# A change to a kernel

A Trainium2 kernel in raw Bass. Each change is traced through the code before it is run; then its result is given, and at the end why.

## The inputs

From the reference program:

~~~python
D_MODEL = 1024
BATCH = 1
SEQ = 512
DEPTH = 1
D_MIX = D_MODEL
D_REC = D_MIX // 2
D_ATT = D_MIX - D_REC
N_LRU_BLOCKS = 8
LRU_BLOCK = D_REC // N_LRU_BLOCKS
LRU_C = 8.0
CONV_WIDTH = 4
HEAD_DIM = 64
N_HEADS = D_ATT // HEAD_DIM
DILATED_PATTERNS = ((128, 1), (512, 4), (2048, 16))
ROPE_THETA = 10000.0
NORM_EPS = 1e-6
NEG_INF = -1e30
D_IN_PROJ = 2 * D_REC + 4 * D_ATT
SPLIT_IDX = (D_REC, 2 * D_REC, 2 * D_REC + D_ATT, 2 * D_REC + 2 * D_ATT, 2 * D_REC + 3 * D_ATT)
GRID_W = 64
CTX_LEN = 256
N_BRANCH = 3
BRANCH_WIDTH = D_MODEL // 2
POOL_WINDOWS = (2, 4, 8, 16)
POOL_GROUPS = len(POOL_WINDOWS)
POOL_GROUP_DIM = BRANCH_WIDTH // POOL_GROUPS
DIFF_HEAD_DIM = 64
DIFF_HEADS = BRANCH_WIDTH // (2 * DIFF_HEAD_DIM)
DIFF_V_DIM = 2 * DIFF_HEAD_DIM
DIFF_QK_WIDTH = DIFF_HEADS * 2 * DIFF_HEAD_DIM
DIFF_V_WIDTH = DIFF_HEADS * DIFF_V_DIM
ROPE_AXIS_FREQS = DIFF_HEAD_DIM // 4
Q_BLOCK = 128
RWKV_HEAD = 64
RWKV_HEADS = BRANCH_WIDTH // RWKV_HEAD
DECAY_LORA = 64
def setup_inputs(seed=0):
    out = dict(first_inputs(seed))
    for name, value in second_inputs(seed + 1).items():
        if name != "x":
            out[name + "_2"] = value
    return out
def setup_inputs(seed=0):
    import zlib
    import numpy as np
    out = dict(_drawn_inputs(seed))
    spreads = {}
    factors = {'conv_b': 3.531,
     'b_rg_a': 8.0,
     'b_rg_x': 8.0,
     'norm1_g_2': 4.24,
     'norm2_g_2': 3.234,
     'pool_scale_2': 3.405,
     'q_norm_g_2': 8.0,
     'k_norm_g_2': 8.0,
     'lambda_qk_2': 4.548,
     'subln_g_2': 27.596,
     'decay_w2_2': 6.55,
     'aaa_a0_2': 2.711,
     'aaa_a2_2': 3.628,
     'k_k_2': 22.417,
     'k_a_2': 3.399,
     'gn_w_2': 43.028,
     'gn_b_2': 64.0}
    for name, (base, spread) in spreads.items():
        noise = np.random.default_rng([zlib.crc32(name.encode()), seed]).standard_normal(out[name].shape)
        drawn = base * np.exp(spread * noise) if base else spread * noise
        out[name] = jnp.asarray(drawn.astype(out[name].dtype))
    for name, factor in factors.items():
        out[name] = (out[name] * factor).astype(out[name].dtype)
    return out
~~~

## The kernel

This version passes the check below. Parts that the changes do not touch are left out, as marked.

~~~python
import math
from contextlib import ExitStack
import numpy as np
import concourse.bass as bass
from concourse import mybir
F = mybir.dt.float32
I32 = mybir.dt.int32
U32 = mybir.dt.uint32
ALU = mybir.AluOpType
ACT = mybir.ActivationFunctionType
AX = mybir.AxisListType.X
D = 1024
S = 512
CTX = 256
NP = 16
NO = 8
NB = NP + NO
ROUND = 12582912.0
KAPPA = math.exp(-0.5)
EPS = 1e-6
# ... lines 21 to 27 stand in the diff
    ("k_a", 4), ("r_k", 4), ("pscale", 4), ("b_mod", 16), ("npre", 8),
]
COLS = {}
_o = 0
# ... lines 32 to 35 left out
CONST_SPEC = [
    ("ident", 128), ("ones", 128), ("blk64", 128), ("perm1", 128), ("perm2", 128), ("tri", 128),
    ("selp", 36), ("invf", 1), ("sgn", 1), ("iota32", 32), ("grp32", 32), ("iota128", 128), ("ind", 32), ("pick", 3),
# ... lines 39 to 47 left out
CONSTS, NCONST = offsets(CONST_SPEC)
# ... lines 49 to 60 left out
    def up(self, *name):
        self.n += 16
        self.at[name] = self.n
        return self.sem, 16
    def __getitem__(self, name):
        return self.sem, self.at.get(name if isinstance(name, tuple) else (name,), 0)
class Line:
# ... lines 68 to 72 left out
    def wait_ge(self, *tokens):
        for sem, value in tokens:
            if value > self.seen.get(id(sem), 0):
                self.seen[id(sem)] = value
                self.e.wait_ge(sem, value)
    def then_inc(self, *name):
        if not self.chain:
            self.ins.then_inc(self.sem, 1)
            self.n += 1
        assert self.dry or self.at[name] == self.n, name
        assert not self.dry or name not in self.at, name
        self.at[name] = self.n
        return self
    def mark(self, *name):
        self.at[name] = self.n
    def last(self):
        return self.sem, self.n
# ... lines 90 to 97 left out
            ins.then_inc(self.sem, 1)
            self.n += 1
        self.ins = ins
        return self
# ... lines 102 to 110 stand in the diff
    def ts(self, out, a, s1, s2, op0, op1=None):
        self.begins()
        if s2 is None:
            return self.ends(self.e.tensor_scalar(out, a, s1, None, op0))
        return self.ends(self.e.tensor_scalar(out, a, s1, s2, op0, op1))
# ... lines 116 to 118 left out
    def cp(self, out, a):
        self.begins()
        return self.ends(self.e.tensor_copy(out, a))
# ... lines 122 to 124 left out
    def zero(self, out, value=0.0):
        self.begins()
        return self.ends(self.e.memset(out, value))
# ... lines 128 to 190 left out
    def get(self, w, dt=None, **dims):
        a = self.t[:, self.top:self.top + w]
        self.top += w
        assert self.top <= self.n, (self.top, self.n)
        if dt is not None:
            a = a.bitcast(dt)
        if dims:
            names = " ".join(dims)
            a = a.rearrange(f"p ({names}) -> p {names}", **dims)
        return a
def bc(ap, n):
    return ap.unsqueeze(2).broadcast_to([128, ap.shape[1], n])
def bm(ap, n):
    return ap.unsqueeze(1).broadcast_to([128, n, ap.shape[1]])
# ... lines 205 to 219 left out
        self.before = {c: order[n - len(bufs)] for n, c in enumerate(order) if n >= len(bufs)}
# ... lines 221 to 238 left out
def build(nc, T_):
    def internal(name, shape, dt=F):
        return nc.dram_tensor(name, shape, dt, kind="Internal").ap()
    mods1 = internal("mods1", (3072,))
    mods2 = internal("mods2", (2, 6144))
    xd = internal("xd", (128, 4096))
# ... lines 245 to 257 stand in the diff
        PSUM = ctx.enter_context(nc.psum_tensor("psum", [128, 8, 512], F))
        def sem(n):
            return ctx.enter_context(nc.semaphore(n))
        T, V, A, G, Y = Line(sem("s_pe"), False), Line(sem("s_dve"), True), Line(sem("s_act"), True), \
            Line(sem("s_pool"), True), Line(sem("s_sp"), False)
        ps = Psum(PSUM)
        counts = []
        def dma(name):
            counts.append(Count(sem("d_" + name)))
            return counts[-1]
# ... lines 268 to 275 stand in the diff
        d_xgo, d_yoo = [dma("xgo0"), dma("xgo1")], [dma("yoo0"), dma("yoo1")]
        d_sp, d_kr, d_gw = [dma(f"sp{i}") for i in range(3)], [dma("kr0"), dma("kr1")], [dma(f"gw{i}") for i in range(3)]
        d_b4 = [dma("b40"), dma("b41")]
        d_gs, d_gl = dma("gs"), [dma(f"gl{i}") for i in range(8)]
        d_y12, d_out = [dma(f"y12_{i}") for i in range(4)], dma("out")
        ar = Arena(A_, NCOL)
# ... lines 282 to 284 left out
        cs, lamc, iov, iovn = ar.get(256, k=8, v=32), ar.get(1), ar.get(16, I32), ar.get(1, I32)
        C = {n: cst[:, a:b] for n, (a, b) in CONSTS.items()}
        P = {n: par[:, a:b] for n, (a, b) in COLS.items()}
        ident, ones = C["ident"], C["ones"]
# ... lines 289 to 301 left out
        VN, GB = [ar.get(2048, t=4, s=512) for _ in range(2)]
# ... lines 303 to 307 left out
        posb, ang, rk, ru = tm[0].bitcast(I32), tm[1], tm[2], tm[3]
# ... lines 309 to 313 left out
        G1, np_, gsc, shc, n1, gs1, sh1, sq2 = [dead.get(1024) for _ in range(8)]
# ... lines 315 to 317 left out
        ar.top = base + 2048
# ... lines 319 to 335 left out
        ar.top = mark2
# ... lines 337 to 347 left out
        ar.top = mark4
        GW, GBi, B2 = W2.rearrange("p (m s) -> p m s", m=4), A2.rearrange("p (m s) -> p m s", m=4), R
        def place(first, w, **dims):
            for r in (*first, ar):
# ... lines 352 to 388 left out
        b01_top = mark2 + 10240 + SMALL + 8192
        assert b01_top >= mark4
        ar.top = b01_top
# ... lines 392 to 394 left out
        br = [early, B01[:, 1], B2]
        ar.top = mark2 + 10240
        GP, GM = [ar.get(32, t=4, e=8) for _ in range(2)]
        GI, TIx = [ar.get(32, U32, t=4, e=8) for _ in range(2)]
        TV = ar.get(32, t=4, e=8)
        EQ, LE, IN, RK, Q_, QP, DM = [ar.get(128, t=4, e=32) for _ in range(7)]
# ... lines 401 to 413 stand in the diff
        sq3 = n2
        WRT = ar.get(288, k=8, e=36)
        assert ar.top <= mk_top
        ar.top = mark2 + 2048
        ht3 = [ar.get(1024) for _ in range(4)]
        tt_ = [ar.get(512) for _ in range(2)]
        ar.top = mark2 + 8192
        YO = [ar.get(1024) for _ in range(2)]
        ar.top = keep
# ... lines 423 to 426 left out
        ar.top = mark2
        XG = [ar.get(1024) for _ in range(2)]
# ... lines 429 to 431 left out
        rowC = ar.get(1024)
# ... lines 433 to 437 left out
        WE = Stream(ebufs, [dma(f"we{i}") for i in range(8)], used(NP))
        WO = Stream(ebufs[0:6], [dma(f"wo{i}") for i in range(6)], used(NO))
        y12 = [[ebufs[i // 2][:, 1024 * (2 * (i % 2) + j):1024 * (2 * (i % 2) + j + 1)] for j in range(2)] for i in range(4)]
# ... lines 441 to 445 left out
        def load(c):
            if c in W.before:
                Y.wait_ge(T["w", W.before[c]])
            Y.dma(W.buf(c), T_["w"][c], W.count(c).up("w", c))
# ... lines 450 to 458 left out
        def modulation_columns(j):
            T.wait_ge(A["mr", j], d_cst["cst"], *ps.take(ALL8, "mc", j))
            row, b = mrow[j % 3], ps["mc", j]
            for m in range(4):
                T.mm(b[:, m:m + 1], row[:, m * 128:(m + 1) * 128], C["pick"][:, 0:1], True, True)
# ... lines 464 to 471 left out
        def turn8_act(name, n, dst, i):
            A.wait_ge(T[name, n, 0])
            A.act(dst[:, 0:4, c4(i)], q4(ps[name, n, 0]), ACT.Copy).then_inc(name, n, 0)
            ps.free(A.last(), name, n, 0)
        def turn8_dve(name, n, dst, i):
            V.wait_ge(T[name, n, 1])
            V.cp(dst[:, 4:8, c4(i)], q4(ps[name, n, 1])).then_inc(name, n, 1)
            ps.free(V.last(), name, n, 1)
        def pre_sync():
            Y.dma(par, T_["params"], d_par.up("par"))
            Y.dma(cst, T_["consts"], d_cst.up("cst"))
            Y.dma(bias[0:18, :], T_["bias"], d_bias.up("bias"))
# ... lines 484 to 488 left out
        def pre_tensor():
# ... lines 490 to 494 left out
            for i in range(4):
                T.wait_ge(V["n1", i])
# ... lines 497 to 500 left out
        def pre_scalar():
# ... lines 502 to 515 left out
            A.act(small1[:, 12:16], small1[:, 0:4], ACT.Sqrt, bias=eps[:, 0:1], scale=1.0 / D).then_inc("sq1")
# ... lines 517 to 526 left out
        def pre_vector():
# ... lines 528 to 534 left out
            V.zero(eps[:, 2:3], value=0.0).then_inc("eps")
# ... lines 536 to 542 left out
            for i in range(4):
                V.ts(ht1[i], X[:, i, :], small1[:, 24 + i:25 + i], None, ALU.mult).then_inc("n1", i)
# ... lines 545 to 562 left out
        def proj1_tensor():
            def rotate(c, m):
                yield
                T.wait_ge(V["raw1", c, m], *ps.take(ALL8, "rot1", c, m))
                T.mm(ps["rot1", c, m], C["perm1"], tm[m % 2], True, True).then_inc("rot1", c, m)
# ... lines 568 to 601 left out
        def proj1_vector():
            def rotate(c, m):
# ... lines 604 to 606 left out
                V.cp(raw, b).then_inc("raw1", c, m)
# ... lines 608 to 674 left out
        def ada_gpsimd(j):
            dst = mods1[j * 512:(j + 1) * 512].unsqueeze(0) if j < 6 else mods2[:, (j - 6) * 512:(j - 5) * 512]
# ... lines 677 to 844 left out
        def att_vector():
            def gated(i):
                V.wait_ge(T["yt", i])
                V.cp(YBT[:, :, c4(i)], q4(ps["yt", i])).then_inc("ybt", i)
# ... lines 849 to 881 left out
        def out1_sync():
# ... lines 883 to 885 left out
            Y.wait_ge(T["pv1", 31], V["yb", 3], V["yan"], A["yr", 3], *mods_stored(15))
# ... lines 887 to 922 left out
        def out1_scalar():
            def rms(x, n):
                A.act(sq2, x, ACT.Square, accum_out=nst[:, n:n + 1])
                A.act(nst[:, 16 + n:17 + n], nst[:, n:n + 1], ACT.Sqrt, bias=eps[:, 0:1], scale=1.0 / D).then_inc("nst", n)
            A.wait_ge(T["yt", 3], V["ybt", 3])
            for i in range(4):
# ... lines 929 to 939 left out
                if i in (1, 2):
                    A.wait_ge(d_n1["n1"])
# ... lines 942 to 947 left out
        def out1_vector():
# ... lines 949 to 956 left out
            V.wait_ge(d_g1["np"])
            V.tt(G1, G1, np_, ALU.mult)
            for i in range(4):
# ... lines 960 to 963 left out
                V.cp(mx[:, 512:1024], ps["mix", i, 1]).then_inc("mix", i)
# ... lines 965 to 969 left out
                if i == 0:
                    V.wait_ge(d_n1["n1"], d_n3["gs1"])
# ... lines 972 to 999 left out
        def proj2_tensor():
            def pooled(m):
                yield
                T.wait_ge(V["pool", m], d_tb["sub"], *ps.take(ALL8, "pw", m))
                T.mm(ps["pw", m], PW[:, m, :], pt[(m + 1) % 2][:, 0:512], True, True).then_inc("pw", m)
            def normed(n, m):
# ... lines 1006 to 1008 left out
                T.mm(ps["bs", n, m][:, 0:w], C["blk64"], sq_of[n](m), True, True).then_inc("bs", n, m)
                if n != "kc":
                    yield
                    T.wait_ge(V["nrm", n, m], *ps.take(ALL8, "rot2", n, m))
                    T.mm(ps["rot2", n, m], C["perm2"], raw_of[n](m), True, True).then_inc("rot2", n, m)
# ... lines 1014 to 1063 left out
        def proj2_vector():
            def pooled(m):
# ... lines 1066 to 1069 left out
                src, step, n, j = u, 1, 528, 0
                while step < w:
                    dst = pt[j % 2]
                    n2_ = n - step
                    V.tt(dst[:, 0:n2_], src[:, 0:n2_], src[:, step:step + n2_], ALU.add)
                    src, n, step, j = dst, n2_, step * 2, j + 1
                o, dst = 8 - w // 2, pt[j % 2]
                V.wait_ge(d_tb["sub"])
                V.tt(dst[:, 0:512], src[:, o:o + 512], RP["cnt"][:, m * 512:(m + 1) * 512], ALU.mult)
                V.tt(dst[:, 0:512], dst[:, 0:512], u[:, 8:520], ALU.subtract).then_inc("pool", m)
# ... lines 1080 to 1101 left out
            V.zero(PP).then_inc("pz")
# ... lines 1103 to 1123 left out
        def diff_tensor():
            def out(i):
                T.wait_ge(V["yd", i], *ps.take(XBANK, "tb", i))
                for q in range(4):
                    T.tr(ps["tb", i][:, c4(q)], ATN[i % 2][:, c4(q)], ident)
                T.then_inc("tb", i)
# ... lines 1130 to 1155 left out
        def diff_scalar():
            A.wait_ge(T["end2"], V["end2"], d_br["b0"])
            for x in range(NX + 3):
# ... lines 1159 to 1173 left out
                if 0 <= x - 3 < NX and IT2[x - 3][1] == 3:
# ... lines 1175 to 1177 left out
                    if i > 0:
                        A.wait_ge(V["yd", i - 1])
                    if i > 1:
                        A.wait_ge(T["tb", i - 2])
# ... lines 1182 to 1185 left out
                    A.act(st2[:, 36:40], st2[:, 32:36], ACT.Sqrt, bias=eps[:, 0:1], scale=1.0 / 128).then_inc("yd", i)
            A.mark("end3")
        def diff_vector():
            def out(i):
                V.wait_ge(T["tb", i])
                V.cp(B1[:, :, c4(i)], q4(ps["tb", i])).then_inc("b1", i)
                ps.free(V.last(), "tb", i)
            for x in range(NX + 3):
# ... lines 1194 to 1212 left out
                if 0 <= x - 3 < NX and IT2[x - 3][1] == 3:
# ... lines 1214 to 1216 left out
                    V.wait_ge(A["yd", i])
                    V.rec(st2[:, 40:44], st2[:, 36:40])
                    V.tt(y4, y4, bc(st2[:, 40:44], 128), ALU.mult)
                    V.stt(y, y, LAM1, SUB, ALU.mult, ALU.mult).then_inc("yd", i)
# ... lines 1221 to 1226 left out
        def gate_load(i):
            n, m, h_ = i // 16, i // 2 % 8, i % 2
            if i > 2:
                Y.wait_ge(T["gw", i - 3])
            src = T_["w"][34 + 2 * n + m // 4, :, 1024 * (m % 4) + 512 * h_:1024 * (m % 4) + 512 * h_ + 512]
            Y.dma(GP3[i % 3].rearrange("p k n -> p (k n)"), src, d_gw[i % 3].up(i))
        def proj3_sync():
            for c in (30, 31, 32, 33):
                load(c)
            Y.wait_ge(*end3())
# ... lines 1237 to 1242 left out
        def proj3_tensor():
# ... lines 1244 to 1251 left out
            def keys(m):
                for hf, (o, n) in enumerate(((0, 512), (512, 256))):
                    T.wait_ge(A["kq", m], *ps.take(ALL8, "kb", m, hf))
                    T.mm(ps["kb", m, hf][:, 0:n], C["blk64"], kt[m % 2][:, o:o + n], True, True).then_inc("kb", m, hf)
# ... lines 1256 to 1322 left out
        def proj3_vector():
# ... lines 1324 to 1340 left out
            for c, m, fi in TILES3:
# ... lines 1342 to 1357 left out
                for dst, o, n in ((dl, 258, 512), (dc, 1, 256)):
                    if dst is not None:
                        V.ts(dst, pr[:, o:o + n], m01[:, fi:fi + 1], None, ALU.mult)
                        V.stt(dst, pr[:, o - 1:o - 1 + n], P["mu0"][:, fi:fi + 1], dst, ALU.mult, ALU.add)
                        V.stt(dst, pr[:, o + 1:o + 1 + n], P["mu1"][:, fi:fi + 1], dst, ALU.mult, ALU.add)
# ... lines 1363 to 1369 left out
        end4 = lambda: (T["end4"], V["end4"], A["end4"], d_rw["masks"])
        def rec_order():
            def slot(n):
                inv = ["g1", "g2", "kn", "ti", "x1", "u1", "x2", "u2", "x3", "u3", "x4", "u4", "x5", "u5"] if n < 6 else []
# ... lines 1374 to 1422 left out
        h8 = lambda a: a.rearrange("p (h n) -> p h n", h=8)
        m4 = lambda a: a.rearrange("p (m n) -> p m n", m=4)
        lat = lambda d, n: recs[d].order[n] >= 2
# ... lines 1426 to 1432 stand in the diff
                        gate_load(i)
                Y.wait_ge(A["gt", *GJ[j]])
                Y.dma(gd[j], GO, d_gs.up("gs", j))
# ... lines 1436 to 1461 left out
        def finish_vector(d, n, c, q_, st, y_done):
# ... lines 1463 to 1477 left out
            V.wait_ge(d_gn["gn_b_2"])
# ... lines 1479 to 1489 left out
        def rec_tensor(step, d, n, h_, fin):
# ... lines 1491 to 1498 left out
            elif step in ("g1", "g2"):
# ... lines 1500 to 1605 left out
        def rec_scalar(step, d, n, h_, fin):
# ... lines 1607 to 1641 left out
            elif step in ("a", "s"):
                nm, dst = (("x0", B.X0), ("sa", B.SA))[step == "s"]
# ... lines 1644 to 1665 left out
        def rec_gpsimd():
            G.wait_ge(*end4())
            for d in range(2):
# ... lines 1669 to 1671 left out
                G.zero(recs[d].MP[0]).then_inc("z", d)
# ... lines 1673 to 1675 left out
            for n in range(1, 6):
                for d in range(2):
# ... lines 1678 to 1680 left out
                    for t in range(3):
                        if t or lat(d, n):
                            src, o = kd[t].rearrange("p (m s) -> p m s", m=4), 128 * c - (256 if t == 0 else 0)
# ... lines 1684 to 1689 left out
        def rec_vector(step, d, n, h_, fin):
            B, c = recs[d], recs[d].order[n]
            GB, GK, AR, TT = B.GB[n % 2], B.GK[n % 2], B.AR[n % 2], B.TT[n % 2]
# ... lines 1693 to 1725 left out
            elif step in ("g1", "g2"):
                nm, dst = (("b", GB), ("k", GK))[step == "g2"]
# ... lines 1728 to 1771 left out
            elif step == "a":
                if (n, h_) == (0, 0):
                    V.wait_ge(G["z", d])
                    V.zero(B.MP[0]).then_inc("mp", d, 0)
# ... lines 1776 to 1797 left out
        def merge_sync():
            def gate(j):
                Y.dma(gt[j % 8], gd[j], d_gl[j % 8].up(j))
            Y.wait_ge(*rend(0), d_gs["gs", 23])
            for j in range(8):
                gate(j)
            Y.wait_ge(*rend(1))
            Y.dma(B01[:, 1].rearrange("p m s -> p (m s)"), brd[1], d_re1.up("b1"))
            for j in range(8, 24):
                Y.wait_ge(V["mg", *GJ[j - 8]])
                gate(j)
                if j == 9:
                    Y.wait_ge(T["br", 0, 7])
# ... lines 1811 to 1815 left out
        def merge_gpsimd():
            G.wait_ge(T["lu", 0, 5, 5], V["tu", 0, 5])
            G.dma(early.rearrange("p m s -> p (m s)"), brd[0], d_re0.up("b0"))
            for c in (40, 41):
# ... lines 1820 to 1822 left out
                G.dma(W.buf(c), T_["w"][c], d_b4[c - 40].up("w"))
            G.dma(X.rearrange("p t d -> p (t d)"), xd, d_xb.up("x"))
            G.wait_ge(T["br0"], V["br0"], A["br0"])
            G.dma(rowA, mods2[0, 2048:3072].partition_broadcast(128), d_rt.up("rowA"))
            G.dma(gs2, mods2[0, 4096:5120].partition_broadcast(128), d_rt.up("gs"))
            G.dma(sh2, mods2[0, 3072:4096].partition_broadcast(128), d_rt.up("sh"))
            G.dma(n2, T_["norm2_g_2"].partition_broadcast(128), d_rt.up("n2"))
            G.dma(WRT, T_["w_router"].rearrange("(k p) e -> p k e", p=128), d_rt.up("wr"))
            G.dma(TOK, T_["tok"], d_rt.up("tok"))
        def merge_tensor(last):
            for n, m in GJ:
                cb = 40 + n
                T.wait_ge(d_b4[n]["w"] if n < 2 else W.landed(cb), *ps.take(BRBANK, "br", n, m))
                if m == 0:
                    T.wait_ge(*([d_re0["b0"]], [d_re1["b1"]], [A["b2", c] for c in (2, 3, 4, 5)])[n])
                for k in range(4):
                    T.mm(ps["br", n, m], wq(cb)[:, k, c4(m)], br[n][:, k, :], k == 0, k == 3)
                T.then_inc("br", n, m)
# ... lines 1841 to 1855 left out
        def merge_vector(last):
            V.wait_ge(*rend(0), *rend(1))
            for j, (n, m) in enumerate(GJ):
                if (n, m) == (2, 0):
                    V.mark("br0")
                    V.wait_ge(T["br0"], A["br0"])
                    V.zero(onesr, value=1.0)
                    V.zero(GP, value=-3.0e38)
# ... lines 1864 to 1870 stand in the diff
                if n == 0:
                    V.tt(MG[:, m, :], gg, ps["br", n, m], ALU.mult)
                    ps.free(V.last(), "br", n, m)
                else:
                    V.tt(gg, gg, ps["br", n, m], ALU.mult)
                    ps.free(V.last(), "br", n, m)
                    V.tt(MG[:, m, :], MG[:, m, :], gg, ALU.add)
                V.then_inc("mg", n, m)
                for g in last:
                    next(g, None)
        at_row = lambda i, j: rowC[:, 512 * j + 128 * i:512 * j + 128 * i + 128]
        in_pair = lambda i, j: (Q_, QP)[j].rearrange("p t e -> p (t e)")[:, NP * i:NP * i + NP]
        in_over = lambda i, j: (Q_, QP)[j].rearrange("p t e -> p (t e)")[:, NO * i:NO * i + NO]
        SIX, RANK, SLOT = (0, 1, 2, 3, 4, 5), (6,), (7,)
        def route_tensor():
            def out(i, hf):
                T.wait_ge(W.landed(43 + hf), *ps.take(SIX, "ow", i, hf))
                for k in range(8):
                    T.mm(ps["ow", i, hf], MG[:, k, c4(i)], wk(43 + hf)[:, k, :], k == 0, k == 7)
                T.then_inc("ow", i, hf)
# ... lines 1891 to 1897 left out
            def rank(i):
                T.wait_ge(V["in", i], *ps.take(RANK, "rank", i))
                T.mm(ps["rank", i][:, 0:32], C["tri"], IN[:, i, :], True, False)
                T.mm(ps["rank", i][:, 0:32], ones, SUM[:, i, :], False, True).then_inc("rank", i)
            def slots(i):
                for j in range(2):
                    T.wait_ge(V["slot", i, j])
                    T.mm(ps["slots"][:, 0:NP], at_row(i, j), in_pair(i, j), (i, j) == (0, 0), (i, j) == (3, 1))
            T.wait_ge(V["mg", 2, 7], *ps.take(SLOT, "slots"))
            for i in range(5):
# ... lines 1908 to 1911 left out
                if i:
                    T.wait_ge(V["h3", i - 1])
                    turn8("f4", i - 1, ht3[i - 1], SIX)
                if i < 4:
                    out(i, 1)
                if i > 1:
                    slots(i - 2)
# ... lines 1919 to 1921 left out
            slots(3)
            T.then_inc("slots")
            T.wait_ge(*ps.take(RANK, "cnt"))
            T.mm(ps["cnt"][:, 0:32], ones, SUM[:, 4, :], True, True).then_inc("cnt")
            T.mark("end5")
        def over_slots_tensor(p):
            if p == 12:
                T.wait_ge(*ps.take(ALL8, "slots2"))
                for i in range(4):
                    for j in range(2):
                        T.wait_ge(V["slot2", i, j])
                        T.mm(ps["slots2"][:, 0:NO], at_row(i, j), in_over(i, j), (i, j) == (0, 0), (i, j) == (3, 1))
                T.then_inc("slots2")
        def route_scalar():
            ss = small
            for i in range(5):
                if i:
                    turn8_act("f4", i - 1, HT, i - 1)
                if i < 4:
                    A.wait_ge(V["x2", i])
                    A.act(sq3, X[:, i, :], ACT.Square, accum_out=ss[:, i:i + 1])
                    A.act(ss[:, 8 + i:9 + i], ss[:, i:i + 1], ACT.Sqrt, bias=eps[:, 0:1], scale=1.0 / D).then_inc("ss", i)
            A.wait_ge(V["gex"])
            A.act(gex, gex, ACT.Exp).then_inc("gex")
            A.wait_ge(V["dif"])
# ... lines 1947 to 1955 stand in the diff
                xs = X[:, i, hf * 512:(hf + 1) * 512]
                V.wait_ge(T["ow", i, hf])
                V.tt(tt_[hf], ps["ow", i, hf], rowA[:, hf * 512:(hf + 1) * 512], ALU.mult)
                ps.free(V.last(), "ow", i, hf)
                V.wait_ge(d_xb["x"])
                V.tt(xs, xs, tt_[hf], ALU.add)
            def group(i):
                V.wait_ge(T["rt", i])
                V.cp(GP[:, i, 0:4], ps["rt", i][:, 0:4])
                V.max8(GM[:, i, :], GP[:, i, :])
                V.index8(GI[:, i, :], GM[:, i, :], GP[:, i, :])
                V.cp(grp[:, i:i + 1], GI[:, i, 0:1])
                V.ts(EQ[:, i, :], C["grp32"], grp[:, i:i + 1], None, ALU.is_equal)
                V.pred(LE[:, i, :], EQ[:, i, :].bitcast(U32), ps["rt", i][:, 4:36])
                ps.free(V.last(), "rt", i)
            def expert(i):
                V.max8(TV[:, i, :], LE[:, i, :])
                V.index8(TIx[:, i, :], TV[:, i, :], LE[:, i, :])
                V.cp(EF[:, i, :], TIx[:, i, 0:2])
                V.ts(E1[:, i, :], C["iota32"], EF[:, i, 0:1], None, ALU.is_equal)
                V.ts(E2[:, i, :], C["iota32"], EF[:, i, 1:2], None, ALU.is_equal)
                V.tt(IN[:, i, :], E1[:, i, :], E2[:, i, :], ALU.add)
                V.tt(SUM[:, i + 1, :], SUM[:, i, :], IN[:, i, :], ALU.add).then_inc("in", i)
# ... lines 1979 to 1985 stand in the diff
                V.tt(prod, E12[:, i], bm(b, 2), ALU.mult)
                V.red(R12[:, i, :].unsqueeze(2), prod, ALU.add)
                V.ts(Q12[:, i, :], R12[:, i, :], 63.5, 1000.0, ALU.is_ge, ALU.mult)
                V.tt(Q12[:, i, :], Q12[:, i, :], H64[:, i, :], ALU.add)
                V.tt(P12[:, i, :], Q12[:, i, :], R12[:, i, :], ALU.add)
                for j in range(2):
                    V.ts(at_row(i, j), C["iota128"], P12[:, i, j:j + 1], None, ALU.is_equal).then_inc("slot", i, j)
                V.cp(RK[:, i, :], b)
                ps.free(V.last(), "rank", i)
            for i in range(5):
# ... lines 1996 to 2006 left out
                if i < 4:
                    V.wait_ge(A["ss", i])
                    V.rec(ss[:, 16 + i:17 + i], ss[:, 8 + i:9 + i])
                    V.stt(ht3[i], X[:, i, :], ss[:, 16 + i:17 + i], gs2, ALU.mult, ALU.mult)
                    V.tt(ht3[i], ht3[i], sh2, ALU.add).then_inc("h3", i)
                if i:
# ... lines 2013 to 2019 stand in the diff
            V.wait_ge(A["gex"])
            V.red(sm_, gex, ALU.add)
            V.rec(pg, sm_)
            V.tt(dif.unsqueeze(2), TV[:, :, 1:2], TV[:, :, 0:1], ALU.subtract).then_inc("dif")
# ... lines 2024 to 2028 left out
            V.cp(Gg[:, :, 0], g1_)
            V.cp(Gg[:, :, 1], g2_).then_inc("gate")
            V.wait_ge(T["cnt"])
            V.cp(cnt, ps["cnt"][:, 0:32])
            ps.free(V.last(), "cnt")
            V.mark("end5")
        def over_slots_vector():
# ... lines 2036 to 2041 left out
            V.cp(iovn, OVi[:, 31:32])
            for j in range(2 * NO):
# ... lines 2044 to 2048 left out
            V.cp(iov, EID).then_inc("iov")
# ... lines 2050 to 2055 left out
            V.ts(EB, C["iota32"], NP - 0.5, 64.0 * NB - NP, ALU.is_ge, ALU.mult)
            V.tt(EB, EB, C["iota32"], ALU.add)
            V.tt(DM, Q_, bm(OVx, 4), ALU.add)
            V.ts(IN, DM, NO + 0.5, 64.0 * NB - NO, ALU.is_ge, ALU.mult)
            V.tt(DM, DM, IN, ALU.add)
            V.stt(DM, DM, NP - 1.0, bm(EB, 4), ALU.add, ALU.subtract)
            V.tt(DM, DM, QP, ALU.mult)
            yield
            V.tt(DM, DM, bm(EB, 4), ALU.add)
            V.stt(DM, RK, float(NB), DM, ALU.mult, ALU.add)
# ... lines 2066 to 2072 stand in the diff
            V.ts(PT, PT, -ROUND, None, ALU.add)
            V.stt(DF, PT, -float(NB), DF, ALU.mult, ALU.add)
# ... lines 2075 to 2098 stand in the diff
            for n, (p, q) in enumerate(used(NP)):
                Y.wait_ge(free[n] if n < 8 else T["we", WE.before[p, q]])
                chunk = 45 + 3 * (p + NP * (q % 2)) + q // 2
                Y.dma(WE.buf((p, q)), T_["w"][chunk], WE.count((p, q)).up("w", (p, q)))
        def expert_turn_tensor(T, ps, p, xg):
            T.wait_ge(xg)
            for half_ in range(2):
                T.wait_ge(*ps.take(ALL8, "tn", p, half_))
                for q in range(4):
                    T.tr(ps["tn", p, half_][:, c4(q)], XG[p % 2][:, c4(4 * half_ + q)], ident)
                T.then_inc("tn", p, half_)
# ... lines 2110 to 2136 left out
        def experts_tensor(T, V, A, ps, W_, xg, n, over_slots=lambda p: None):
            expert_turn_tensor(T, ps, 0, xg[0]["xg", 0])
            for p in range(n + 1):
# ... lines 2140 to 2145 left out
                if p + 1 < n:
                    expert_turn_tensor(T, ps, p + 1, xg[(p + 1) % 2]["xg", p + 1])
# ... lines 2148 to 2150 left out
        def experts_vector(T, V, A, ps, n, over_slots=iter(())):
            def turn(p):
                for half_ in range(2):
                    V.wait_ge(T["tn", p, half_])
                    if p > 1:
                        V.wait_ge(T["en", p - 2, 1])
                    V.cp(XT[p % 2][:, 4 * half_:4 * half_ + 4, :], q4(ps["tn", p, half_])).then_inc("xt", p, half_)
                    ps.free(V.last(), "tn", p, half_)
            turn(0)
            for p in range(n + 1):
# ... lines 2161 to 2167 left out
                    V.tt(AC[p % 2], SGm[p % 2], ps["en", p, 1], ALU.mult).then_inc("ac", p)
                    ps.free(V.last(), "en", p, 1)
                if p + 1 < n:
# ... lines 2171 to 2177 stand in the diff
                    if p > 1:
                        A.wait_ge(V["ac", p - 2])
                    A.act(SGm[p % 2], ps["en", p, 0], ACT.Sigmoid).then_inc("sg", p)
                if p >= 1:
                    A.wait_ge(T["eb", p - 1])
                    if p > 2:
                        A.wait_ge(T["dn", p - 3, 1])
                    A.act(ACT_T[(p - 1) % 2], q4(ps["eb", p - 1]), ACT.Copy).then_inc("act", p - 1)
                    ps.free(A.last(), "eb", p - 1)
                    if p > 2:
                        A.wait_ge(yo[(p - 1) % 2]["yo", p - 3])
                    for hf in range(2):
# ... lines 2190 to 2197 stand in the diff
        def over_load(r, p, q):
            if (p, q) in WO.before:
                Y.wait_ge(oT["we", WO.before[p, q]])
            src = T_["w"][0] if Y.dry else T_["w"][bass.ds(r * 3 + (45 + q // 2), 1)][0]
            Y.dma(WO.buf((p, q)), src, WO.count((p, q)).up("w", (p, q)))
        def over_sync(e):
            Y.wait_ge(*end6())
            for p in range(NO + 1):
                r = [None if Y.dry else e.value_load(iov[0:1, j:j + 1], min_val=0, max_val=31) for j in (p, p + NO) if p < NO]
                for q in range(4 if p < NO else 0):
                    over_load(r[q % 2], p, q)
                for q in (4, 5):
# ... lines 2210 to 2221 stand in the diff
            experts_tensor(oT, oV, oA, ops, WO, d_xgo, NO)
            oT.mark("end")
        def over_vector(e):
            oV.wait_ge(*end6())
            experts_vector(oT, oV, oA, ops, NO)
# ... lines 2227 to 2241 stand in the diff
        def tail_scalar():
            for i in range(4):
                tA.wait_ge(d_y12[i][1], V["gate"])
                tA.act(y12[i][0], y12[i][0], ACT.Identity, scale=Gg[:, i, 0:1]).then_inc("y", i)
        def tail_vector():
            tV.wait_ge(d_rc["rowC"])
            for i in range(4):
                b0, b1 = y12[i]
                tV.wait_ge(tA["y", i], d_y12[i][1])
                tV.stt(b0, b1, Gg[:, i, 1:2], b0, ALU.mult, ALU.add)
                tV.tt(b0, b0, rowC, ALU.mult).then_inc("y", i)
# ... lines 2253 to 2258 stand in the diff
            Y.wait_ge(d_out[3])
        def fork(e, over, *lines):
            for n in lines:
                n.begin(e, False)
            lines[0].wait_ge(V["iov"])
            r = e.value_load(iovn[0:1, 0:1], min_val=0, max_val=2 * NO)
            with e.If(r > 0):
                over(e)
        def tensor_program(e):
# ... lines 2268 to 2284 left out
            experts_tensor(T, V, A, ps, WE, d_xg, NP, over_slots_tensor)
            T.mark("end6")
            if e is None:
                oT.begin(None, True)
                over_tensor(None)
            else:
                fork(e, over_tensor, oT)
        def vector_program(e):
# ... lines 2293 to 2307 left out
            experts_vector(T, V, A, ps, NP, over_slots_vector())
            V.mark("end6")
            if e is None:
                oV.begin(None, True)
                over_vector(None)
            else:
                fork(e, over_vector, oV)
            tV.begin(e, e is None)
            tail_vector()
        def scalar_program(e):
# ... lines 2318 to 2327 left out
            for i, step in enumerate(ORDER):
                rec_scalar(*step, fin)
                for j in GATE_END.get(i, ()):
# ... lines 2331 to 2337 stand in the diff
                over_scalar(None)
            else:
                fork(e, over_scalar, oA)
            tA.begin(e, e is None)
            tail_scalar()
        def gpsimd_program(e):
# ... lines 2344 to 2354 left out
            G.mark("end6")
            if e is None:
                over_gpsimd(None)
            else:
                seen = dict(G.seen)
                G.wait_ge(V["iov"])
                r = e.value_load(iovn[0:1, 0:1], min_val=0, max_val=2 * NO)
# ... lines 2362 to 2364 left out
            tG.begin(e, e is None)
            tail_gpsimd()
        def sync_program(e):
            Y.begin(e, e is None)
# ... lines 2369 to 2379 left out
            else:
                seen = dict(Y.seen)
                Y.wait_ge(V["iov"])
                r = e.value_load(iovn[0:1, 0:1], min_val=0, max_val=2 * NO)
                with e.If(r > 0):
                    over_sync(e)
                Y.seen = seen
# ... lines 2387 to 2393 left out
        ops.begin()
# ... lines 2395 to 2474 left out
def mask_constants():
# ... lines 2476 to 2478 left out
    for d in range(2):
        lv = []
        for b in range(6):
            m = 1 << b
            same = t // (2 * m) == s // (2 * m)
            tb, sb_ = (t // m) % 2, (s // m) % 2
            lv.append(same & ((tb == 1) & (sb_ == 0) if d == 0 else (tb == 0) & (sb_ == 1)))
        c["lm%d" % d] = np.concatenate(lv, 1)
        before = (t < s) if d == 0 else (t > s)
# ... lines 2488 to 2540 left out
~~~

## The check

Each version is built for the chip and then run in the instruction-level simulator with its race detector on. The run must end, and the outputs must be finite and agree with the reference within bounds. A version can fail by a data race, a semaphore race, a deadlock, NaN or inf, wrong values, a read of memory that it has not written, or a refusal by the build. The simulator fills memory that was never written with NaN and refuses most reads of bytes that still belong to an earlier tile.

## Change 1, to the kernel above

~~~diff
--- before.py
+++ after.py
@@ -21,7 +21,8 @@
 GN_EPS = 64e-5
 NCOL = 53100
 WOVEN = 14
-SMALL = 1868
+SMALL = 1864
+NOBODY = 2000
 COL_SPEC = [
     ("c", 8), ("c2", 8), ("cc", 8), ("conv_w", 16), ("conv_b", 4), ("b_a", 4), ("b_x", 4), ("lam", 4),
     ("norm_rec", 4), ("qn", 1), ("kn", 1), ("mu0", 15), ("mu1", 15), ("w0", 8), ("a0", 8), ("k_k", 4),
@@ -102,9 +103,9 @@
     def dma(self, out, in_, signal):
         self.e.dma_start(out, in_).then_inc(*signal)
     def gather(self, out, src, idx, signal):
-        self.e.indirect_dma_start(out, None, src, bass.IndirectOffsetOnAxis(ap=idx, axis=0)).then_inc(*signal)
+        self.e.indirect_dma_start(out, None, src, bass.IndirectOffsetOnAxis(ap=idx, axis=0), bounds_check=2 * S - 1, oob_is_err=False).then_inc(*signal)
     def scatter(self, dst, idx, src, signal):
-        self.e.indirect_dma_start(dst, bass.IndirectOffsetOnAxis(ap=idx, axis=0), src, None).then_inc(*signal)
+        self.e.indirect_dma_start(dst, bass.IndirectOffsetOnAxis(ap=idx, axis=0), src, None, bounds_check=2 * S - 1, oob_is_err=False).then_inc(*signal)
     def tt(self, out, a, b, op):
         self.begins()
         return self.ends(self.e.tensor_tensor(out, a, b, op))
@@ -245,13 +246,13 @@
     kd = [internal(f"kd{i}", (128, w)) for i, w in enumerate((2048, 3072, 3072))]
     gd = internal("gd", (24, 128, 512))
     brd = internal("brd", (2, 128, 2048))
-    fd = internal("fd", (S, D))
-    yd = internal("yd", (128 * NB, D))
-    ydv = yd.rearrange("(r b) d -> r b d", b=NB)
+    fd = internal("fd", (2 * S, D))
+    yd = internal("yd", (2 * S, D))
+    ydv = yd.rearrange("(j t p) d -> j t p d", j=2, p=128)
     out_d = T_["out"].rearrange("o (t p) d -> p (o t) d", p=128)
     x_in = T_["x"].rearrange("o (t p) d -> p (o t) d", p=128)
     ctx_in = T_["ctx_2"].rearrange("o (t p) d -> p (o t) d", p=128)
-    fdv = fd.rearrange("(t p) d -> p t d", p=128)
+    fdv = fd.rearrange("(j t p) d -> j p t d", j=2, p=128)
     ctx = ExitStack()
     with ctx:
         A_ = ctx.enter_context(nc.sbuf_tensor("arena", [128, NCOL], F))
@@ -268,8 +269,8 @@
         d_par, d_cst, d_x, d_bias, d_lnc, d_pos, d_wbd, d_na = [
             dma(n) for n in ("par", "cst", "x", "bias", "lnc", "pos", "wbd", "na")]
         d_mod = [dma(f"mod{i}") for i in range(3)]
-        d_g1, d_n1, d_n3, d_tb, d_xd, d_br, d_rw, d_gn, d_y0 = [
-            dma(n) for n in ("g1", "n1", "n3", "tb", "xd", "br", "rw", "gn", "y0")]
+        d_g1, d_n1, d_n3, d_tb, d_xd, d_br, d_rw, d_gn = [
+            dma(n) for n in ("g1", "n1", "n3", "tb", "xd", "br", "rw", "gn")]
         d_xb, d_re0, d_re1, d_rt, d_fd, d_rc = [
             dma(n) for n in ("xb", "re0", "re1", "rt", "fd", "rc")]
         d_xg, d_yo = [dma("xg0"), dma("xg1")], [dma("yo0"), dma("yo1")]
@@ -401,13 +402,13 @@
         E12 = ar.get(256, t=4, j=2, e=32)
         E1, E2 = E12[:, :, 0, :], E12[:, :, 1, :]
         EF, DF, Gg, PT, R12, P12, Q12, H64, COL = [ar.get(8, t=4, e=2) for _ in range(9)]
-        TOKF = ar.get(4)
+        TOKF = ar.get(8, j=2, t=4)
         grp, sm_, pg, dif, exd, g1_, g2_ = [ar.get(4) for _ in range(7)]
         gex = ar.get(16, t=4, e=4)
         OVi, OVx, cnt, ov, o1, onesr = [ar.get(32) for _ in range(6)]
         EID, EB = ar.get(16), ar.get(32)
         SUM = ar.get(160, t=5, e=32)
-        DI, TOK, IDX = ar.get(8, I32, t=4, e=2), ar.get(4, I32), ar.get(NB, I32)
+        TOK, IDX = ar.get(4, I32), ar.get(NB, I32)
         keep = ar.top
         assert keep == mark2 + 10240 + SMALL, keep - mark2 - 10240
         rowA, gs2, sh2, n2 = [ar.get(1024) for _ in range(4)]
@@ -1426,7 +1427,6 @@
         wide3 = lambda d, n: 128 if lat(d, n) else 64
         second = lambda n: n > 3
         def rec_sync():
-            Y.dma(ydv[:, NP:NB, :], T_["zeros"].unsqueeze(1).broadcast_to([128, NO, D]), d_y0.up("y0"))
             for j in range(24):
                 for i in (2 * j + 3, 2 * j + 4):
                     if i < 48:
@@ -1864,7 +1864,9 @@
                     V.zero(SUM[:, 0, :])
                     V.zero(LE, value=-3.0e38)
                     V.wait_ge(d_rt["tok"])
-                    V.cp(TOKF, TOK)
+                    V.cp(TOKF[:, 0, :], TOK)
+                    V.ts(TOKF[:, 1, :], TOKF[:, 0, :], float(S - NOBODY), None, ALU.add)
+                    V.ts(TOKF[:, 0, :], TOKF[:, 0, :], float(-NOBODY), None, ALU.add)
                     V.stt(gs2, gs2, 1.0, n2, ALU.add, ALU.mult)
                 gg = gt[j % 8]
                 V.wait_ge(A["sgt", n, m], T["br", n, m])
@@ -1947,9 +1949,14 @@
             A.act(exd, dif, ACT.Exp).then_inc("exd")
             A.mark("end5")
         def route_gpsimd():
+            G.wait_ge(T["ow", 0, 0], V["mg", 2, 7])
+            for b in XG:
+                G.zero(b)
+            G.mark("xg")
             for i in range(4):
                 G.wait_ge(V["h3", i])
-                G.dma(fdv[:, i, :], ht3[i], d_fd.up(i))
+                for j in range(2):
+                    G.dma(fdv[j, :, i, :], ht3[i], d_fd.up(j, i))
         def route_vector():
             ss = small
             def out(i, hf):
@@ -1979,7 +1986,7 @@
                 V.ts(H64[:, i, :], EF[:, i, :], NP - 0.5, 64.0, ALU.is_ge, ALU.mult)
                 V.stt(COL[:, i, :], H64[:, i, :], -NP / 64.0, EF[:, i, :], ALU.mult, ALU.add)
                 for j in range(2):
-                    V.ts(in_pair(i, j), C["iota32"][:, 0:NP], COL[:, i, j:j + 1], TOKF[:, i:i + 1], ALU.is_equal, ALU.mult)
+                    V.ts(in_pair(i, j), C["iota32"][:, 0:NP], COL[:, i, j:j + 1], TOKF[:, j, i:i + 1], ALU.is_equal, ALU.mult)
             def place(i):
                 V.wait_ge(T["rank", i])
                 b, prod = ps["rank", i][:, 0:32], DM.rearrange("p (a j) e -> p a j e", a=2)[:, i % 2]
@@ -2013,7 +2020,7 @@
                     expert(i - 1)
             place(3)
             V.wait_ge(T["slots"])
-            V.cp(IDX[:, 0:NP], ps["slots"][:, 0:NP]).then_inc("idx")
+            V.ts(IDX[:, 0:NP], ps["slots"][:, 0:NP], float(NOBODY), None, ALU.add).then_inc("idx")
             ps.free(V.last(), "slots")
             V.ts(pg.unsqueeze(2), GM[:, :, 0:1], -1.0, None, ALU.mult)
             V.tt(gex, GP[:, :, 0:4], bc(pg, 4), ALU.add).then_inc("gex")
@@ -2066,7 +2073,6 @@
             for j, E_ in enumerate((E1, E2)):
                 V.tt(E_, E_, DM, ALU.mult)
                 V.red(DF[:, :, j:j + 1], E_, ALU.add)
-            V.cp(DI, DF)
             yield
             V.ts(PT, DF, 0.5 - 0.5 * NB, 1.0 / NB, ALU.add, ALU.mult)
             V.ts(PT, PT, ROUND, None, ALU.add)
@@ -2075,24 +2081,29 @@
             for i in range(4):
                 for j in range(2):
                     V.ts(at_row(i, j), C["iota128"], PT[:, i, j:j + 1], None, ALU.is_equal)
-                    V.ts(in_over(i, j), C["iota32"][:, NP:NB], DF[:, i, j:j + 1], TOKF[:, i:i + 1], ALU.is_equal, ALU.mult)
+                    V.ts(in_over(i, j), C["iota32"][:, NP:NB], DF[:, i, j:j + 1], TOKF[:, j, i:i + 1], ALU.is_equal, ALU.mult)
                     V.then_inc("slot2", i, j)
                 if i % 2:
                     yield
             yield
             V.wait_ge(T["slots2"])
-            V.cp(IDX[:, NP:NB], ps["slots2"][:, 0:NO])
+            V.ts(IDX[:, NP:NB], ps["slots2"][:, 0:NO], float(NOBODY), None, ALU.add)
             V.mark("idx2")
             ps.free(V.last(), "slots2")
-        end5 = lambda: (T["end5"], V["end5"], A["end5"], d_fd[3], d_y0["y0"])
+        end5 = lambda: (T["end5"], V["end5"], A["end5"], d_fd[1, 3])
         def experts_gpsimd():
-            G.wait_ge(V["idx"], d_fd[3])
-            for p in range(NP):
-                if p > 1:
-                    G.wait_ge(T["tn", p - 2, 1])
-                G.gather(XG[p % 2], fd, IDX[:, p:p + 1], d_xg[p % 2].up("xg", p))
-            G.wait_ge(T["slots2"])
-            G.dma(rowC, mods2[0, 5120:6144].partition_broadcast(128), d_rc.up("rowC"))
+            G.wait_ge(V["idx"], d_fd[1, 3], G["xg"])
+            for p in range(NP + 3):
+                if p < NP:
+                    if p > 1:
+                        G.wait_ge(T["tn", p - 2, 1])
+                    G.gather(XG[p % 2], fd, IDX[:, p:p + 1], d_xg[p % 2].up("xg", p))
+                if p > 2:
+                    G.wait_ge(A["yo", p - 3])
+                    G.scatter(yd, IDX[:, p - 3:p - 2], YO[(p - 3) % 2], d_yo[(p - 3) % 2].up("yo", p - 3))
+                if p == NP - 1:
+                    G.wait_ge(T["slots2"])
+                    G.dma(rowC, mods2[0, 5120:6144].partition_broadcast(128), d_rc.up("rowC"))
         def experts_sync():
             free = [T["w", MAIN_CHUNKS[-3]], T["w", 41], T["w", MAIN_CHUNKS[-2]], T["w", MAIN_CHUNKS[-1]],
                     T["rt", 3], T["rt", 3], T["ow", 3, 1], T["rt", 3]]
@@ -2171,7 +2182,7 @@
                     turn(p + 1)
                 if p:
                     next(over_slots, None)
-        def experts_scalar(T, V, A, ps, n, first, yo):
+        def experts_scalar(T, V, A, ps, n, yo):
             for p in range(n + 1):
                 if p < n:
                     A.wait_ge(T["en", p, 0])
@@ -2190,8 +2201,7 @@
                         A.wait_ge(T["dn", p - 1, hf])
                         A.act(YO[(p - 1) % 2][:, hf * 512:(hf + 1) * 512], ps["dn", p - 1, hf], ACT.Copy)
                         ps.free(A.last(), "dn", p - 1, hf)
-                    A.wait_ge(A.last())
-                    A.dma(ydv[:, first + p - 1, :], YO[(p - 1) % 2], yo[(p - 1) % 2].up("yo", p - 1))
+                    A.mark("yo", p - 1)
         end6 = lambda: (T["end6"], V["end6"], A["end6"], G["end6"], d_yo[0]["yo", NP - 2], d_yo[1]["yo", NP - 1])
         oT, oV, oA, oG = Line(sem("o_pe"), False), Line(sem("o_dve"), True), Line(sem("o_act"), True), Line(sem("o_pool"), True)
         ops = Psum(PSUM)
@@ -2210,12 +2220,17 @@
                     if p:
                         over_load(was[q % 2], p - 1, q)
                 was = r
+            Y.wait_ge(d_yoo[0]["yo", NO - 2], d_yoo[1]["yo", NO - 1])
         def over_gpsimd(e):
             G.wait_ge(*end6())
-            for p in range(NO):
-                if p > 1:
-                    G.wait_ge(oT["tn", p - 2, 1])
-                G.gather(XG[p % 2], fd, IDX[:, NP + p:NP + p + 1], d_xgo[p % 2].up("xg", p))
+            for p in range(NO + 3):
+                if p < NO:
+                    if p > 1:
+                        G.wait_ge(oT["tn", p - 2, 1])
+                    G.gather(XG[p % 2], fd, IDX[:, NP + p:NP + p + 1], d_xgo[p % 2].up("xg", p))
+                if p > 2:
+                    G.wait_ge(oA["yo", p - 3])
+                    G.scatter(yd, IDX[:, NP + p - 3:NP + p - 2], YO[(p - 3) % 2], d_yoo[(p - 3) % 2].up("yo", p - 3))
             G.wait_ge(oT["end"], oV["end"], oA["end"], d_yoo[0]["yo", NO - 2], d_yoo[1]["yo", NO - 1])
         def over_tensor(e):
             oT.wait_ge(*end6())
@@ -2227,15 +2242,11 @@
             oV.mark("end")
         def over_scalar(e):
             oA.wait_ge(*end6())
-            experts_scalar(oT, oV, oA, ops, NO, NP, d_yoo)
+            experts_scalar(oT, oV, oA, ops, NO, d_yoo)
             oA.mark("end")
             oA.wait_ge(d_yoo[0]["yo", NO - 2], d_yoo[1]["yo", NO - 1])
         tV, tA, tG = Line(sem("t_dve"), True), Line(sem("t_act"), True), Line(sem("t_pool"), True)
         def tail_gpsimd():
-            tG.wait_ge(*end6(), d_y0["y0"])
-            for i in range(4):
-                for j in range(2):
-                    tG.gather(y12[i][j], yd, DI[:, i, j:j + 1], d_y12[i].up(j))
             for i in (0, 2):
                 tG.wait_ge(tV["y", i])
                 tG.tt(X[:, i, :], X[:, i, :], y12[i][0], ALU.add).then_inc("x3", i)
@@ -2253,6 +2264,10 @@
                 if i % 2:
                     tV.tt(X[:, i, :], X[:, i, :], b0, ALU.add).then_inc("x3", i)
         def tail_sync():
+            Y.wait_ge(*end6())
+            for i in range(4):
+                for j in range(2):
+                    Y.dma(y12[i][j], ydv[j, i], d_y12[i].up(j))
             for i in range(4):
                 Y.wait_ge(tV["x3", i] if i % 2 else tG["x3", i])
                 Y.dma(out_d[:, i, :], X[:, i, :], d_out.up(i))
@@ -2331,7 +2346,7 @@
                     gate_scalar(j)
             merge_scalar([fin[0, 5], fin[1, 5]])
             route_scalar()
-            experts_scalar(T, V, A, ps, NP, 0, d_yo)
+            experts_scalar(T, V, A, ps, NP, d_yo)
             A.mark("end6")
             if e is None:
                 oA.begin(None, True)
~~~

### Trace

1. Hunks in order.
- SMALL 1868→1864, new NOBODY=2000.
- gather and scatter get `bounds_check=2 * S - 1` (1023) and `oob_is_err=False`.
- fd and yd become (1024, 1024), with views fdv[j, p, t, d] and ydv[j, t, p, d].
- d_y0 and its zeros DMA go.
- TOKF 4→8 columns; DI (8) goes.
- TOKF holds tok-2000 and tok+512-2000.
- GpSimd zeroes XG, then stores every ht3 twice.
- in_pair and in_over take TOKF[:, j, i].
- IDX is slots+2000, in both parts.
- experts_gpsimd and over_gpsimd issue the scatters, replacing the ScalarE stores.
- `A.mark("yo", p - 1)` replaces A's wait and DMA.
- over_sync waits on d_yoo.
- The tail gathers become Y loads into y12 from ydv.

2. Space. TOKF adds 4 columns and DI frees 8, so keep moves by -4, and 1868-4=1864 satisfies `assert keep == mark2 + 10240 + SMALL`. b01_top also falls by 4 against `assert b01_top >= mark4`. The line setting mark4 is left out, so that margin cannot be computed. The WRT assert only gains room.

3. Token values. `V.cp(TOKF[:, 0, :], TOK)` comes first, then row 1 = tok+(512-2000), then row 0 = tok-2000. Row 1 reads row 0 before the shift, in the right order. Token 0: -2000 and -1488. Token 511: -1489 and -977. Each is below 2^24 and exact in fp32. The pointer scalar `TOKF[:, j, i:i + 1]` is [128,1] in SBUF, a legal operand.

4. Slot sums. The matmul adds one-hot row × value over eight (i, j) terms, and each slot takes at most one token. A filled slot gives tok-2000, then `V.ts(IDX[:, 0:NP], ps["slots"]..., float(NOBODY)...)` gives tok (0..511) for j=0 or 512+tok for j=1. An empty slot gives 0 or -0, then 2000. PSUM is read as fp32 and SBUF written as int32, which the old copy did as a conversion; VectorE computes in fp32 and converts. Index 2000 > 1023 is dropped. All 1024 legal indices name rows of fd, and both halves are written by `for j in range(2)`.

5. Are gathered rows with index 2000 unwritten memory? They stay as they were. `for b in XG: G.zero(b)` fills both buffers, and experts_gpsimd waits `G["xg"]`. G chains both memsets, so G.mark records the count after both memsets, and the wait is on their completion. Later tiles keep finite rows of tile p-2. The overflow pass finds the same finite content. TensorE may therefore transpose all 128 rows.

6. Is XG free at the zeroing? XG is mark2..mark2+2048. The wait is `T["ow", 0, 0], V["mg", 2, 7]`: on the in-order TensorE, every branch matmul is before ow 0, and every gate tile has been read by VectorE. MG is still read by ow(1..3). MG takes 4096 columns; ht3[0] at mark2+2048 is written while ow reads of MG remain, so MG cannot cover that part. Its allocation line is left out, and so is what else lived in those 2048 columns. The GpSimd tile writes are otherwise ordered after the TensorE and VectorE users by that wait.

7. fd stores. d_fd counts eight DMAs: (0,0), (1,0) ... (0,3), (1,3), ending at 128. Readers wait `d_fd[1, 3]`, the full count, so sharing one semaphore is harmless. Both printed old users of d_fd[3] were renamed. A missed key would silently give 0 through `self.at.get(...,0)`; none is printed.

8. Loop by hand, n=16. p=0,1,2: gathers 0, 1, and 2 (after tn 0). p=3: gather 3 after tn 1, then wait A["yo",0], scatter 0 from YO[0] with IDX column 0. A at its p=3 writes YO[0] for expert 2 and first waits d_yo[0]["yo",0]=16, which is that scatter. Middle, p=8: gather 8 after tn 6, then scatter 5. p=15: gather 15, scatter 12, wait slots2, rowC load. p=16,17,18: scatters 13, 14, 15.

9. Can this cycle? TensorE in trip p turns tile p+1, needing gather p+1, which on G follows scatter p-3. That needs A's trip p-2, and so TensorE down products of trip p-2, already issued. A's trip e+1 needs scatter e-2, behind gather e+1, needing tn e-1, older still. At p=15, slots2 is produced in TensorE's over_slots_tensor(12), which needs no scatter 13 or later except through the same two-trip distance; A trip 14, awaiting scatter 11, gets it at G trip 14. No cycle forms. The overflow loop has n=8 with the same distances: last scatters 5, 6, 7 at p=8, 9, 10.

10. YO completeness. A.mark follows both half copies, so G waits for ScalarE completion of both; that replaces the removed `A.wait_ge(A.last())`. Reusing d_yo[k]: scatter e+2 is issued after A wrote e+2, which waited for scatter e. One DMA per semaphore is in flight.

11. Do two scatters conflict in DRAM? Scatters e and e+1 use different semaphores and may overlap. Each (token, j) row occurs once: rank ≥ 63.5 adds 1000 to P12, removing the token from the main one-hot, and in_over matches DF only on 16..23. So rows are disjoint, and the duplicated 2000 is dropped. The Trainium skill warns of repeated destination indices; none lands. A detector claiming all of yd for each scatter would complain; how it counts dynamic rows is not printed.

12. Is every yd row written? Each pair lands in main or overflow. Without overflow the branch is skipped and all 1024 rows come from the main scatters. The zeros load is therefore no longer needed.

13. Overflow end. `Y.wait_ge(d_yoo[0]["yo", NO - 2], d_yoo[1]["yo", NO - 1])` inside the branch orders all overflow scatters before Y's tail loads. Scatter 7 follows oA["yo",7], which follows the last down product, so oT has finished reading the ebufs. The next tail_sync wait is `end6()`, covering main users and both d_yo finals. Y.seen is restored after the branch, harmlessly.

14. Tail. y12[i][j] is [128,1024], and so is ydv[j,i]. ScalarE waits `d_y12[i][1]`=32, the full total of two DMAs. VectorE waits it too. GpSimd waits tV["y",i], which follows these, so losing its own end6 wait opens nothing. The load order is i then j, matching the count.

15. rowC is loaded after T["slots2"], its last printed reader as at_row, and is read after `d_rc["rowC"]`. IDX columns 16..23 are written by VectorE while main scatters read columns below 16: disjoint; end6 orders the overflow reads.

16. Weighing: no certain fault follows. Remaining doubts are the hidden mark4 margin, the earlier tenant of XG, and how the detector treats overlapping scatters on yd. The riskiest new access is the gather that skips rows of XG, closed by `G.wait_ge(V["idx"], d_fd[1, 3], G["xg"])` after the memsets. The forecast is a pass.

Verdict before the run: it passes the check (chance of passing: 77 in 100).

### Result

The version passed the check. It also gave the right result on a Trainium2 chip.

## Why change 1 passed

A near version failed with a data race:

~~~text
RaceCondition: Single-core race (core 0)
WRITE(arena) without proper synchronization with prior op READ(arena) which is PE instruction #5617, but this WRITE is only synchronized with PE instructions through #5604.
Prior Instruction I-6306 :  PE Matmult wait:S[s_dve]>=1069 out=[dt.float32@psum_set+512:[[4096, 128], [1, 512]]] in=[dt.float32@arena_set+24051:[[53100, 128], [1, 512]], dt.float32@arena_set+384:[[53100, 128], [1, 128]]] start_tensor_calc=True stop_tensor_calc=False tile_size=(128, 128) tile_position=(0, 0) 
Current Instruction I-14221 :  PL Memset out=[dt.float32@arena_set+24051:[[53100, 128], [1, 1024]]] mode=Const constant=0  update:S[s_pool]++1
~~~

From that version to this one:

~~~diff
--- before.py
+++ after.py
@@ -1950,4 +1950,5 @@
             A.mark("end5")
         def route_gpsimd():
+            G.wait_ge(T["ow", 0, 0], V["mg", 2, 7])
             for b in XG:
                 G.zero(b)
~~~

The easiest place to break is the new memset of XG, because that storage is reused. `XG = [ar.get(1024) for _ in range(2)]` starts at mark2, and TensorE still reads those columns late in the branch merge.

The passing version puts `G.wait_ge(T["ow", 0, 0], V["mg", 2, 7])` before `for b in XG: G.zero(b)`. The near version lacks only that line. Its message names the pair: Memset I-14221 writes 1024 columns from arena column 24051, while Matmult I-6306 reads 512 from the same column. The Pool memset is ordered only through PE #5604, and the reader is PE #5617, 13 later.

The reader is likely a k = 0 branch matmul, with a `br[n][:, k, :]` slice as its 512-wide operand: it starts a group without stopping it. Which branch it belongs to depends on left-out allocation lines.

The code issues every branch matmul before `ow` (0, 0), and the TensorE skill page says matmuls complete in program order, so the wait on `ow` (0, 0) covers them all. The deciding rule comes from the message: a write must be synchronized with the earlier read. After the memset, `G.wait_ge(V["idx"], d_fd[1, 3], G["xg"])` orders the zeros before the gathers that may skip rows.

The trace in hindsight. The forecast was right. Step 6 decided it: it asked whether XG is free at the zeroing and quoted the wait that the near version lacks. Step 5 closed the other half, the rows skipped by index 2000.

Step 6 left the earlier tenant of XG open because its allocation is not printed; the near run shows a TensorE operand there. The last step still ranked the gather above the memset as the riskiest access. Step 2 rested on the left-out mark4 line, and the build's success settles that assert. The pass also settles step 11's doubt for the simulator: its detector accepted the scatters to yd here. The separate correct chip run agrees with the values.

To carry over. When a change adds an early memset to a buffer that overlays older storage, check that it waits for the last reader of the old contents, as well as that later users wait for the memset.
